# A change to a kernel

A Trainium2 kernel in Tile. Each change is traced through the code before it is run; then its result is given, and at the end why.

## The inputs

From the reference program:

~~~python
D_MODEL = 2048
BATCH = 1
SEQ = 256
DEPTH = 1
HEAD_DIM = 128
N_HEADS_TOTAL = D_MODEL // HEAD_DIM
N_HEADS_A = N_HEADS_TOTAL // 2
N_HEADS_B = N_HEADS_TOTAL - N_HEADS_A
DIFF_QK_DIM = HEAD_DIM // 2
WIDTH_A = N_HEADS_A * HEAD_DIM
WIDTH_B = N_HEADS_B * HEAD_DIM
MIX_WIDTH = WIDTH_A + WIDTH_B
IN_PROJ_WIDTH = 3 * WIDTH_A + 3 * WIDTH_B
DILATED_PATTERNS = ((128, 1), (512, 4), (2048, 16))
D_FF = -(-8 * D_MODEL // (3 * 256)) * 256
ROPE_THETA = 10000.0
RMS_EPS = 1e-6
Q_BLOCK = 128
CHUNK = 64
ROPE_THETA_2 = 500000.0
N_MEM = 256
EPS = 1e-6
MLA_HEADS = 8
MLA_NOPE = 128
MLA_ROPE = 64
MLA_V = 128
MLA_Q_LORA = 512
MLA_KV_LORA = 256
DSA_HEADS = 8
DSA_HEAD_DIM = 128
DSA_ROT = DSA_HEAD_DIM // 4
IDX_HEADS = 16
IDX_DIM = 64
IDX_ROT = IDX_DIM // 4
TOPK_MAX = 256
X_HEADS = 4
X_HEAD_DIM = 128
D_FF_2 = 4 * D_MODEL
MIX_WIDTH_2 = MLA_HEADS * MLA_V + DSA_HEADS * DSA_HEAD_DIM
D_IN = int(sum(IN_SPLITS))
_drawn_inputs = setup_inputs
def setup_inputs(seed=0):
    out = dict(first_inputs(seed))
    for name, value in second_inputs(seed + 1).items():
        if name != "x":
            out[name + "_2"] = value
    return out
def setup_inputs(seed=0):
    import zlib
    import numpy as np
    out = dict(_drawn_inputs(seed))
    spreads = {}
    factors = {'g_out_a': 2.715,
     'lambda_q1': 2.81,
     'lambda_k1': 8.0,
     'lambda_q2': 8.0,
     'g_subln_b': 3.432,
     'g_mix_2': 2.994,
     'g_cq_2': 8.0,
     'g_ckv_2': 8.0,
     'g_cross_2': 8.0,
     'g_mem_2': 8.0,
     'g_mlp_2': 9.739,
     'g_final_2': 7.868}
    for name, (base, spread) in spreads.items():
        noise = np.random.default_rng([zlib.crc32(name.encode()), seed]).standard_normal(out[name].shape)
        drawn = base * np.exp(spread * noise) if base else spread * noise
        out[name] = __import__('jax').numpy.asarray(drawn.astype(out[name].dtype))
    for name, factor in factors.items():
        out[name] = (out[name] * factor).astype(out[name].dtype)
    return out
~~~

## The kernel

This version passes the check below. Parts that the changes do not touch are left out, as marked.

~~~python
import math
from collections import deque
from contextlib import ExitStack, nullcontext
import numpy as np
import concourse.bass as bass
import concourse.tile as tile
from concourse import mybir
from concourse._compat import with_exitstack
F32 = mybir.dt.float32
F32R = mybir.dt.float32r
I32 = mybir.dt.int32
AF = mybir.ActivationFunctionType
ALU = mybir.AluOpType
AX = mybir.AxisListType
PSUM = bass.MemoryType.PSUM
D = 2048
OFF4 = 100
EPS = 1e-6
NEG = -1e30
LOW = -3e38
ADD, SUB, MUL, MAX, MIN = ALU.add, ALU.subtract, ALU.mult, ALU.max, ALU.min
# ... lines 22 to 29 stand in the diff
            per = max(1, 1024 // w)
            self.pieces = [list(range(a, min(a + per, nk))) for a in range(0, nk, per)]
        else:
            self.pieces = [None]
class Stream:
    def __init__(self, tc, rawp, hip, lop, bufs, ahead):
        self.tc, self.nc, self.rawp, self.hip, self.lop = tc, tc.nc, rawp, hip, lop
        self.items, self.flat = [], []
        self.loaded = self.split = self.held = 0
        self.bufs, self.ahead = bufs, ahead
    def add(self, item):
        item.pos = len(self.items)
        self.items.append(item)
        self.flat += [(item, i) for i in range(len(item.pieces))]
        item.last = len(self.flat) - 1
        return item
    def load(self):
        while self.held < self.bufs and self.loaded < len(self.items):
            it = self.items[self.loaded]
            self.loaded += 1
            self.held += 1
            it.raw = self.rawp.tile([128, it.nk, it.w], F32, name="raw")
            for dst, src in it.loads:
                self.nc.sync.dma_start(dst(it.raw), src)
    def upto(self, n):
        nc = self.nc
        self.load()
        while self.split < min(n, len(self.flat)):
            item, i = self.flat[self.split]
            if item.pos >= self.loaded:
# ... lines 60 to 66 stand in the diff
                continue
            ks = item.pieces[i]
            a, b = ks[0], ks[-1] + 1
            hi = self.hip.tile([128, b - a, item.w], F32R, name="hi")
            lo = self.lop.tile([128, b - a, item.w], F32R, name="lo")
            nc.scalar.copy(hi, item.raw[:, a:b])
            nc.vector.tensor_tensor(lo, item.raw[:, a:b], hi.bitcast(F32), op=SUB)
            for k in ks:
                item.parts.append((item.kts[k], hi[:, k - a], lo[:, k - a]))
            if i == len(item.pieces) - 1:
                self.held -= 1
                self.load()
    def use(self, item):
        self.upto(item.last + 1)
        assert len(item.parts) == item.nk
        self.upto(item.last + 1 + self.ahead)
        return item.parts
class Unit:
    def __init__(self, items, halves):
        self.items, self.halves = items, halves
@with_exitstack
def fused_blocks_kernel(ctx: ExitStack, tc: tile.TileContext, io, out):
    nc = tc.nc
    V, A, G, T = nc.vector, nc.scalar, nc.gpsimd, nc.tensor
    cst = ctx.enter_context(tc.tile_pool(name="cst", bufs=1))
    big = ctx.enter_context(tc.tile_pool(name="big", bufs=12))
    rawp = ctx.enter_context(tc.tile_pool(name="rawp", bufs=4))
    hip = ctx.enter_context(tc.tile_pool(name="hip", bufs=5))
    lop = ctx.enter_context(tc.tile_pool(name="lop", bufs=5))
    scr = ctx.enter_context(tc.tile_pool(name="scr", bufs=2))
    sml = ctx.enter_context(tc.tile_pool(name="sml", bufs=4))
    accp = ctx.enter_context(tc.tile_pool(name="accp", bufs=4, space=PSUM))
    mip = ctx.enter_context(tc.tile_pool(name="mip", bufs=4, space=PSUM))
    def b8(shape, name, dt=F32):
        return big.tile(shape, dt, name=name, tag="b8")
    def sc2(shape, name, dt=F32):
        return scr.tile(shape, dt, name=name, tag="s2", bufs=6)
    def sc1(shape, name):
        return scr.tile(shape, F32, name=name, tag="s1", bufs=7)
    def sm(n, name):
        return sml.tile([128, n], F32, name=name, tag="sm", bufs=24)
    def bank():
        return mip.tile([128, 512], F32, name="mi")
    S = Stream(tc, rawp, hip, lop, 4, 4)
    OFF1 = 200
    OFF2 = 200
    OFF3 = 200
    def wsrc(w, r0, nk, c0, n):
        return w[r0:r0 + 128 * nk, c0:c0 + n].rearrange("(k p) n -> p k n", p=128)
    def witem(w, kt0, nk, cols, kbase=0):
        wd = sum(n for _, n in cols)
        loads, o = [], 0
        for c0, n in cols:
# ... lines 120 to 122 left out
    def unit(w, k0, k1, cols, between=None):
        wd = sum(n for _, n in cols)
        step = min(2 if wd > 512 else 4, k1 - k0)
        items = []
        for kt in range(k0, k1, step):
            items.append(S.add(witem(w, kt, min(step, k1 - kt), cols)))
            if between:
                for it in between.pop(0) if between else []:
                    S.add(it)
        halves = [(a, min(512, wd - a)) for a in range(0, wd, 512)]
        return Unit(items, halves)
    def spread(extra, n):
        q, r = divmod(len(extra), n)
        res, i = [], 0
        for j in range(n):
            m = q + (1 if j < r else 0)
            res.append(extra[i:i + m])
# ... lines 140 to 170 stand in the diff
    for p in range(last + 1):
        n = -(-PANELS[p] // 2)
# ... lines 173 to 183 stand in the diff
        k0 = i * 8
        k1 = k0 + ffw[i][1] // 128
        return [unit(w, k0, k1, [(c * 1024, 1024)]) for c in range(2)]
    exf = spread(ada_gtf[1], 16)
    for i, (c0, n) in enumerate(ffw):
        u_gate.append(unit(io["w_gate"], 0, 16, [(c0, n)], exf[i * 4:i * 4 + 4]))
        if i:
            u_down.append(plan_down(io["w_down"], i - 1))
        u_up.append(unit(io["w_up"], 0, 16, [(c0, n)]))
    u_down.append(plan_down(io["w_down"], 5))
    w2 = io["w_in_2"]
    u2_c = unit(w2, 0, 16, [(0, 832), (4928, 80)])
    u2_qi = unit(w2, 0, 16, [(3904, 1024)])
    u2_q = unit(w2, 0, 16, [(832, 1024)])
    u2_k = unit(w2, 0, 16, [(1856, 1024)])
    u2_v = unit(w2, 0, 16, [(2880, 1024)])
    u2_qb = [unit(io["w_qb_2"], 0, 4, [(c, min(1024, 1536 - c))]) for c in (0, 1024)]
    u2_kvb = [unit(io["w_kvb_2"], 0, 2, [(c * 1024, 1024)]) for c in range(2)]
    u2_out = {h: [unit(io["w_out_2"], 8 * h, 8 * h + 8, [(c * 1024, 1024)]) for c in range(2)] for h in (1, 0)}
    u_mk = unit(io["w_k_cross_2"], 0, 16, [(0, 512)])
    u_xq = unit(io["w_q_cross_2"], 0, 16, [(0, 512)])
    u_mv = unit(io["w_v_cross_2"], 0, 16, [(0, 512)])
    u_xo = [unit(io["w_o_cross_2"], 0, 4, [(c * 1024, 1024)]) for c in range(2)]
    u_up2, u_down2 = [], []
    for i in range(8):
# ... lines 209 to 215 stand in the diff
            try:
                next(side[0])
                return
            except StopIteration:
                side.popleft()
    def drain(until=None):
# ... lines 222 to 227 stand in the diff
        for i, item in enumerate(u.items):
            parts = S.use(item)
            for c0, n in u.halves:
                for kt, wh, wl in parts:
                    first = kt == u.items[0].kts[0]
                    last = kt == u.items[-1].kts[-1]
                    for t in range(2):
                        if (c0, t) not in ps:
                            ps[c0, t] = accp.tile([128, 512], F32, name="acc")
                        p = ps[c0, t][:, :n]
                        T.matmul(p, xh(kt, t), wh[:, c0:c0 + n], start=first, stop=False)
                        T.matmul(p, xh(kt, t), wl[:, c0:c0 + n], start=False, stop=False)
                        T.matmul(p, xl(kt, t), wh[:, c0:c0 + n], start=False, stop=last)
                        debt[0] += rate
                        while debt[0] >= 1:
                            debt[0] -= 1
                            pump()
                if i == ni - 1:
                    for t in range(2):
                        evac(c0, n, t, ps[c0, t][:, :n])
            if pre and i in pre:
# ... lines 249 to 270 stand in the diff
    G.memset(mhalf, -0.5)
    def rstd_of(ss, n, width, name="rstd", pool=None):
        m = sm(n, name + "m")
        V.tensor_scalar(m, ss, 1.0 / width, EPS, op0=MUL, op1=ADD)
# ... lines 275 to 280 stand in the diff
    A.activation(sil, pt[:, :16], AF.Silu)
# ... lines 282 to 304 stand in the diff
        V.tensor_scalar(cb[:, 0:16], cb[:, 0:16], 1.0, None, op0=ADD)
        V.tensor_scalar(cb[:, 119:120], cb[:, 119:120], 1.0 - (0.8 - 0.6), None, op0=MUL)
        yield
        pf = sc2([4, 128], "pf")
        V.tensor_copy(pf, pi)
        ps = bank()
        T.transpose(ps[:, :4], pf, ident[:4, :4])
        pc = sm(4, "pc")
        V.tensor_copy(pc, ps[:, :4])
        ang = sc2([128, 192], "ang")
        for i in range(2):
            V.tensor_scalar(ang[:, i * 64:(i + 1) * 64], inv[:, :64], pc[:, i:i + 1], None, op0=MUL)
            V.tensor_scalar(ang[:, 128 + i * 32:160 + i * 32], inv[:, 64:], pc[:, 2 + i:3 + i], None, op0=MUL)
        yield
# ... lines 319 to 332 left out
        A.activation(kk, ang, AF.Sin, scale=0.5)
        V.tensor_tensor(kk, kk, kk, op=MUL)
# ... lines 335 to 339 left out
        V.tensor_reduce(ls, pr, axis=AX.X, op=ADD)
# ... lines 341 to 345 left out
    gmix, gcross, gmem, gmlp = (cb[:, 48 + 16 * i:64 + 16 * i] for i in range(4))
# ... lines 347 to 350 left out
        ps = bank()
# ... lines 352 to 354 left out
    P = [b8([128, 2, 1024], f"p{u}") for u in range(6)]
    def mod_parts(hi, lo, src, kts, gs, bs):
        for i in range(0, len(kts), 2):
            ps = bank()
            m = min(2, len(kts) - i)
            for j in range(m):
                kt = kts[i + j]
                for t in range(2):
                    T.transpose(ps[:, j * 256 + t * 128:j * 256 + (t + 1) * 128],
                                src[t][:, kt * 128:(kt + 1) * 128], ident)
            tm = sc2([128, 2, 256], "tm")
            for j in range(m):
                A.activation(tm[:, j], ps[:, j * 256:(j + 1) * 256], AF.Identity,
                             scale=gs(i + j), bias=bs(i + j))
            A.copy(hi[:, i:i + m], tm[:, :m])
            V.tensor_tensor(lo[:, i:i + m], tm[:, :m], hi[:, i:i + m].bitcast(F32), op=SUB)
    def gain_parts(hi, lo, ps, w, g):
        A.activation(hi, ps, AF.Copy, scale=g)
        V.scalar_tensor_tensor(lo, ps, g, hi.bitcast(F32), op0=MUL, op1=SUB)
    hpan = {}
    def panel(p):
        n, k = PANELS[p], kp[p]
        st = pan[p][0]
        ps = columns(st, 0, n)
        gs = sm(n, "gs")
        bs = sm(n, "bs")
        V.tensor_tensor(gs, ps[:, 0:n], bsc[:, k:k + n], op=ADD)
        V.tensor_tensor(gs, gs, gpa[:, k:k + n], op=MUL)
        ps = columns(st, 1, n)
        V.tensor_tensor(bs, ps[:, 0:n], bsh[:, k:k + n], op=ADD)
        if n <= 4:
            h = b8([128, 2, n, 256], "hpan", F32R)
            hi, lo = h[:, 0], h[:, 1]
        else:
            hi, lo = (b8([128, n, 256], "hpan", F32R) for _ in range(2))
# ... lines 390 to 395 stand in the diff
        off, step = tab
        cs = sincos[:, 0, off:off + w * step:step][:, None, :].to_broadcast([128, n, w])
        sn = sincos[:, 1, off:off + w * step:step][:, None, :].to_broadcast([128, n, w])
        for a, b in views:
            t1 = sc2([128, n, w], "rt1")
            t2 = sc2([128, n, w], "rt2")
            G.tensor_tensor(t1, b, sn, op=MUL)
            G.tensor_tensor(t2, a, sn, op=MUL)
            V.tensor_tensor(a, a, cs, op=MUL)
            V.tensor_tensor(b, b, cs, op=MUL)
            V.tensor_tensor(a, a, t1, op=SUB)
            V.tensor_tensor(b, b, t2, op=ADD)
# ... lines 408 to 412 left out
    def softmax(ps, bias, scale, den, tag="u"):
# ... lines 414 to 422 left out
        ps = bank()
# ... lines 424 to 429 left out
        ps = bank()
# ... lines 431 to 435 left out
        st = [dict() for _ in range(n)]
# ... lines 437 to 460 left out
    def score2(ps, qT, kT, start=True, stop=True):
        T.matmul(ps[:, 0:128], qT[:, 0:128], kT[:, 0:128], start=start, stop=stop)
        T.matmul(ps[:, 128:384], qT[:, 128:256], kT[:, 0:256], start=start, stop=stop)
    def tr_pair(srcs):
        ps = bank()
        for j, s in enumerate(srcs):
            T.transpose(ps[:, j * 128:(j + 1) * 128], s, ident)
        return ps
# ... lines 469 to 474 left out
    def attn_a():
# ... lines 476 to 487 left out
        def s2(h, st):
            st["pT"] = p_transpose(st["u"])
        def s3(h, st):
# ... lines 491 to 500 left out
    def attn_b():
# ... lines 502 to 527 left out
        def s2(h, st):
            st["pT"] = p_transpose(st["u"])
        def s3(h, st):
# ... lines 531 to 546 left out
    def lh(hi, lo, k0=0):
        return (lambda kt, t: hi[:, kt - k0, t * 128:(t + 1) * 128],
                lambda kt, t: lo[:, kt - k0, t * 128:(t + 1) * 128])
    ga, gb = attn_a(), attn_b()
    for p in range(last + 1):
        for u in range(6):
            def evac(c0, n, t, ps, u=u, p=p):
                dst = P[u][:, t, c0:c0 + n]
                if p == 0:
                    A.copy(dst, ps)
                else:
                    V.tensor_tensor(dst, ps, dst, op=ADD)
# ... lines 559 to 566 left out
    drain()
    mxA = [b8([128, 8, 256], f"mxA{i}", F32R) for i in range(2)]
    for _ in mix_parts(lambda h, t: P[0][:, t, h * 128:(h + 1) * 128], gouta, *mxA):
# ... lines 570 to 572 left out
    xh, xl = lh(*mxA)
    for c in range(2):
        def evac(c0, n, t, ps, c=c):
            A.copy(y[t][:, c * 1024 + c0:c * 1024 + c0 + n], ps)
        gemm(u_out[0][c], xh, xl, evac)
    drain()
    mxB = [b8([128, 8, 256], f"mxB{i}", F32R) for i in range(2)]
    for _ in mix_parts(lambda h, t: P[3][:, t, (h % 2) * 512 + (h // 2) * 128:(h % 2) * 512 + (h // 2) * 128 + 128],
                       gsub, *mxB):
# ... lines 582 to 585 left out
    def bcast_gate(st, c0, row_g, name):
        assert st["left"] == 0
        g = b8([128, D], name)
        G.dma_start(g, row_g.to_broadcast([128, D]))
        acc = st["acc"]
        acc = acc[:, 0]
        for j in range(4):
            br = sc2([1, 512], "brow")
            G.dma_start(br, io["b_ada"][:, c0 + j * 512:c0 + (j + 1) * 512])
            a = acc[0:1, j * 512:(j + 1) * 512]
            V.tensor_tensor(a, a, br, op=ADD)
        yield
        for j in range(4):
            ps = bank()
            T.matmul(ps, ones, acc[:, j * 512:(j + 1) * 512], start=True, stop=True)
            V.tensor_tensor(g[:, j * 512:(j + 1) * 512], ps, g[:, j * 512:(j + 1) * 512], op=MUL)
# ... lines 602 to 639 stand in the diff
        V.tensor_tensor(gs, ps[:, :16], bscf, op=ADD)
# ... lines 641 to 662 stand in the diff
    def hid_parts(i, nk):
        hid[i] = [b8([128, 8, 256], f"hid{j}", F32R) for j in range(2)]
        for k in range(0, nk, 2):
            ps = tr_pair([gh[i][:, t, (k + j) * 128:(k + j + 1) * 128] for j in range(2) for t in range(2)])
            h = hid[i][0][:, k:k + 2].rearrange("p a b -> p (a b)")
            A.copy(h, ps)
            V.tensor_tensor(hid[i][1][:, k:k + 2].rearrange("p a b -> p (a b)"), ps, h.bitcast(F32), op=SUB)
            yield
    def down(units, i, evac_of):
        xh, xl = lh(hid[i][0], hid[i][1], i * 8)
        for c in range(2):
            gemm(units[c], xh, xl, evac_of(c))
    def z_evac(i):
        def of(c):
            def evac(c0, n, t, ps):
                a = c * 1024 + c0
                dst = z[t][:, a:a + n]
                if i == 0:
                    A.copy(dst, ps)
# ... lines 682 to 688 stand in the diff
    for i, (f0, fn) in enumerate(ffw):
        gh[i] = b8([128, 2, 1024], "gh")
        def evac(c0, n, t, ps, i=i):
            A.activation(gh[i][:, t, c0:c0 + n], ps, AF.Silu)
        gemm(u_gate[i], hx, hl_, evac)
        drain()
        if i:
            down(u_down[i - 1], i - 1, z_evac(i - 1))
        def evac(c0, n, t, ps, i=i):
            d = gh[i][:, t, c0:c0 + n]
            V.tensor_tensor(d, ps, d, op=MUL)
        gemm(u_up[i], hx, hl_, evac)
        side.append(hid_parts(i, fn // 128))
# ... lines 702 to 710 stand in the diff
            for j in range(2):
                k = i + j
# ... lines 713 to 726 stand in the diff
    qi = b8([128, 2, 1024], "qi")
    T2 = 128
    cT = [b8([128, 6, 256], f"cT{j}", F32R) for j in range(2)]
    rc = sml.tile([128, 2, 2], F32, name="rc", bufs=1)
    kkT = sc2([128, 512], "kkT")
    krT, kiT = kkT[:, 0:256], kkT[:, 256:512]
    sco = sc1([128, 384], "sco")
    wi = sml.tile([128, 2, 16], F32, name="wi", bufs=1)
    def c_prep():
        ss = sm(4, "ssc").rearrange("p (m t) -> p m t", m=2)
        for t in range(2):
            square_sum(cq[:, t, 0:512], ss[:, 0, t:t + 1])
            square_sum(cq[:, t, 512:768], ss[:, 1, t:t + 1])
        for i, wd in enumerate((512, 256)):
# ... lines 741 to 761 left out
        ps = tr_pair([kd[:, t, a] for a in range(2) for t in range(2)])
# ... lines 763 to 767 left out
    drain()
# ... lines 769 to 792 left out
        V.tensor_tensor(sco, sco, b_chk, op=ADD)
# ... lines 794 to 807 left out
    drain()
# ... lines 809 to 816 left out
    drain()
    def qb_evac(base):
        def evac(c0, n, t, ps):
            a = base + c0
            for j in range(2):
                lo_, hi_ = max(a, j * 768), min(a + n, (j + 1) * 768)
                if lo_ < hi_:
                    A.activation(qm[j][:, t, lo_ - j * 768:hi_ - j * 768], ps[:, lo_ - a:hi_ - a], AF.Copy,
                                 scale=rc[:, 0, t:t + 1])
        return evac
    def dsa():
# ... lines 828 to 838 left out
        def s2(h, st):
            st["pT"] = p_transpose(st["u"])
        def s3(h, st):
# ... lines 842 to 852 left out
    for c in range(2):
        def evac(c0, n, t, ps, c=c):
            A.activation(kv[c][:, t, c0:c0 + n], ps, AF.Copy, scale=rc[:, 1, t:t + 1])
        gemm(u2_kvb[c], cx, cl, evac)
    drain()
# ... lines 858 to 860 left out
    def mla():
# ... lines 862 to 889 left out
        def s2(h, st):
            st["pT"] = p_transpose(st["u"])
        def s3(h, st):
# ... lines 893 to 896 left out
    def x_evac(c):
        def evac(c0, n, t, ps):
            a = c * 1024 + c0
            V.tensor_tensor(x[t][:, a:a + n], ps, x[t][:, a:a + n], op=ADD)
        return evac
    m2B = [b8([128, 8, 256], f"m2B{i}", F32R) for i in range(2)]
    for _ in mix_parts(lambda h, t: qd[:, t, h * 128:(h + 1) * 128], None, *m2B):
        pass
    side.append(mla())
    for c in range(2):
        gemm(u2_out[1][c], *lh(*m2B, 8), x_evac(c))
    drain()
    m2A = [b8([128, 8, 256], f"m2A{i}", F32R) for i in range(2)]
    for _ in mix_parts(lambda h, t: qm[h // 4][:, t, (h % 4) * 192:(h % 4) * 192 + 128], None, *m2A):
# ... lines 911 to 924 stand in the diff
    def mem_prep():
        for half in range(2):
            mt = b8([128, 2, 1024], "memrow")
            G.dma_start(mt, io["mem_2"][0, :, half * 1024:(half + 1) * 1024].rearrange("(t p) n -> p t n", p=128))
            for t in range(2):
                square_sum(mt[:, t], ssm4[:, t * 2 + half:t * 2 + half + 1])
            yield
            for i in range(0, 8, 2):
                ps = tr_pair([mt[:, t, (i + j) * 128:(i + j + 1) * 128] for j in range(2) for t in range(2)])
                for j in range(2):
                    gain_parts(memT[half][0][:, i + j], memT[half][1][:, i + j], ps[:, j * 256:(j + 1) * 256], 256,
                               gmem[:, half * 8 + i + j:half * 8 + i + j + 1])
                yield
        s2 = sm(2, "s2")
        V.tensor_reduce(s2, ssm4.rearrange("p (t h) -> p t h", h=2), axis=AX.X, op=ADD)
        m = sm(2, "mm")
        V.tensor_scalar(m, s2, 1.0 / D, EPS, op0=MUL, op1=ADD)
# ... lines 942 to 948 stand in the diff
    kvm = b8([128, 2, 1024], "kvm")
    kmT = kvm[:, 0].rearrange("p (h m) -> p h m", h=4)
    vm = kvm[:, 1].rearrange("p (t n) -> p t n", t=2)
    hT = new_hT("hc")
    side.append(x_parts(hT, gcross))
    mh, ml = (lambda kt, t: memT[kt // 8][0][:, kt % 8, t * 128:(t + 1) * 128],
              lambda kt, t: memT[kt // 8][1][:, kt % 8, t * 128:(t + 1) * 128])
    def evac(c0, n, t, ps):
        A.activation(vm[:, t], ps, AF.Copy, scale=rmem[:, t:t + 1])
    gemm(u_mk, mh, ml, evac)
    drain()
    rcx = rstd4(ssc, "rcx")
    def km_parts():
        for hh in range(0, 4, 2):
            ps = tr_pair([vm[:, t, (hh + j) * 128:(hh + j + 1) * 128] for j in range(2) for t in range(2)])
            V.tensor_copy(kmT[:, hh:hh + 2].rearrange("p a b -> p (a b)"), ps)
            yield
    side.append(km_parts())
# ... lines 967 to 973 stand in the diff
        sc = 128 ** -0.5
        def s0(h, st):
            c = slice(h * 128, (h + 1) * 128)
            ps = bank()
            for t in range(2):
                T.transpose(ps[:, t * 128:(t + 1) * 128], xq[:, t, c], ident)
            st["q"] = sc2([128, 256], "qk")
            A.copy(st["q"], ps[:, :256])
        def s1(h, st):
            ps = bank()
            for t in range(2):
                T.matmul(ps[:, t * 256:(t + 1) * 256], st["q"][:, t * 128:(t + 1) * 128], kmT[:, h],
                         start=True, stop=True)
            m = sm(2, "mx")
# ... lines 988 to 994 left out
        def s2(h, st):
# ... lines 996 to 998 left out
        def s3(h, st):
            c = slice(h * 128, (h + 1) * 128)
            ps = bank()
            for t in range(2):
                for k in range(2):
                    T.matmul(ps[:, t * 128:(t + 1) * 128], st["pT"][:, (t * 2 + k) * 128:(t * 2 + k + 1) * 128],
                             vm[:, k, c], start=(k == 0), stop=(k == 1))
            plain_out(ps, st["den"], [xq[:, t, c] for t in range(2)])
        yield from pipeline(4, [s0, s1, s2, s3], (0, 1, 2, 6))
    side.append(cross())
    def evac(c0, n, t, ps):
        A.activation(vm[:, t], ps, AF.Copy, scale=rmem[:, t:t + 1])
    gemm(u_mv, mh, ml, evac, rate=0.25)
    drain()
    oT = [b8([128, 4, 256], f"oT{j}", F32R) for j in range(2)]
    for h in range(0, 4, 2):
        ps = tr_pair([xq[:, t, (h + j) * 128:(h + j + 1) * 128] for j in range(2) for t in range(2)])
# ... lines 1016 to 1037 stand in the diff
        if i:
# ... lines 1039 to 1052 stand in the diff
    d = s[:, None] - s[None, :]
    cnt = ((d >= 0) & (d <= 128)).astype(np.float64)
    cnt += (d >= 0) & (d % 4 == 0)
    cnt += (d >= 0) & (d % 16 == 0)
    dil = np.where(cnt > 0, np.log(np.maximum(cnt, 1)) * 128 ** 0.5, NEG)
    cau = np.where(d >= 0, 0.0, NEG)
    chk = np.where(s[None, :] // 64 <= s[:, None] // 64, 0.0, NEG)
    rows = [ident]
    for b in (dil, cau, chk):
        rows.append(np.concatenate([b[:128, :128], b[128:]], axis=1))
    for theta, half in ((10000.0, 64), (500000.0, 32)):
        e = -np.arange(half, dtype=np.float32) / np.float32(half)
        rows.append(np.broadcast_to(theta ** e.astype(np.float64), (128, half)))
    return np.ascontiguousarray(np.concatenate(rows, axis=1).astype(np.float32))
def kernel(**inputs):
# ... lines 1068 to 1093 left out
    io = {n: nc.dram_tensor(n, v.shape, _mybir.dt.from_np(v.dtype), kind="ExternalInput").ap()
# ... lines 1095 to 1100 left out
~~~

## The check

Each version is built for the chip and then run in the instruction-level simulator with its race detector on. The run must end, and the outputs must be finite and agree with the reference within bounds. A version can fail by a data race, a semaphore race, a deadlock, NaN or inf, wrong values, a read of memory that it has not written, or a refusal by the build. The simulator fills memory that was never written with NaN and refuses most reads of bytes that still belong to an earlier tile. Tile gives a tile its slot at its first write; tiles of one tag take their slots in the order in which the code first writes them, while other ready work may be reordered; a deadlock over slots is found when the kernel is built.

## Change 1, to the kernel above

~~~diff
--- before.py
+++ after.py
@@ -22,8 +22,8 @@
 def prio(tc, off):
     return tc.high_priority(off) if off else nullcontext()
 class Item:
-    def __init__(self, loads, nk, w, kts=None, fold=None):
-        self.loads, self.nk, self.w, self.kts, self.fold = loads, nk, w, kts, fold
+    def __init__(self, loads, nk, w, kts=None, fold=None, prio=0):
+        self.loads, self.nk, self.w, self.kts, self.fold, self.prio = loads, nk, w, kts, fold, prio
         self.raw = None
         self.parts = []
         if fold is None:
@@ -60,7 +60,7 @@
                 return
             self.split += 1
             if item.fold is not None:
-                with prio(self.tc, -OFF4):
+                with prio(self.tc, item.prio):
                     item.fold(item.raw)
                 self.held -= 1
                 self.load()
@@ -140,31 +140,33 @@
             i += m
         return res
     sil = cst.tile([128, 16], F32, name="sil")
-    def folds(dests, n):
-        st = {"acc": None, "left": 16 * len(dests)}
+    def folds(dests, n, prio=0):
+        st = {"acc": None, "left": 16}
         items = []
-        nk = min(8, 2048 // n)
-        for d, c0 in enumerate(dests):
-            for kt in range(0, 16, nk):
-                m = min(nk, 16 - kt)
-                def fold(raw, d=d, kt=kt, m=m):
-                    if st["acc"] is None:
-                        st["acc"] = b8([128, len(dests), n], "ada")
-                    acc = st["acc"][:, d]
-                    st["left"] -= m
-                    for k in range(m):
-                        s = sil[:, kt + k:kt + k + 1]
-                        if kt + k == 0:
-                            V.tensor_scalar(acc, raw[:, k], s, None, op0=MUL)
-                        else:
-                            V.scalar_tensor_tensor(acc, raw[:, k], s, acc, op0=MUL, op1=ADD)
-                items.append(Item([(lambda raw: raw, wsrc(io["w_ada"], kt * 128, m, c0, n))], m, n, fold=fold))
+        m = len(dests)
+        nk = max(1, 2048 // (m * n))
+        for kt in range(0, 16, nk):
+            def fold(raw, kt=kt):
+                if st["acc"] is None:
+                    st["acc"] = b8([128, m, n], "ada")
+                acc = st["acc"].rearrange("p m n -> p (m n)")
+                st["left"] -= nk
+                for k in range(nk):
+                    s = sil[:, kt + k:kt + k + 1]
+                    if kt + k == 0:
+                        V.tensor_scalar(acc, raw[:, k], s, None, op0=MUL)
+                    else:
+                        V.scalar_tensor_tensor(acc, raw[:, k], s, acc, op0=MUL, op1=ADD)
+            items.append(Item([(lambda raw, d=d: raw[:, :, d * n:d * n + n], wsrc(io["w_ada"], kt * 128, nk, c0, n))
+                               for d, c0 in enumerate(dests)], nk, m * n, fold=fold, prio=prio))
         return st, items
     PANELS = (4, 6, 6)
     kp = [sum(PANELS[:p]) for p in range(len(PANELS) + 1)]
     last = len(PANELS) - 1
     pan = [folds([D + kp[p] * 128, kp[p] * 128], PANELS[p] * 128) for p in range(last + 1)]
-    ada_gta, ada_scf, ada_shf, ada_gtf = (folds([i * D], D) for i in (2, 4, 3, 5))
+    ada_gta, ada_scf, ada_shf, ada_gtf = (folds([i * D], D, -OFF4) for i in (2, 4, 3, 5))
+    EARLY = 16
+    late = ada_gta[1] + ada_scf[1] + ada_shf[1]
     for it in pan[0][1]:
         S.add(it)
     u_in = []
@@ -173,11 +175,12 @@
         if p < last:
             ex = spread(pan[p + 1][1], 6 * n - 3) + [[]] * 3
         else:
-            ex = spread(ada_gta[1], 6 * n)
+            ex = spread(late[:EARLY], 6 * n)
         u_in.append([unit(io["w_in"], kp[p], kp[p + 1], [(u * 1024, 1024)], ex[u * n:u * n + n]) for u in range(6)])
-    ex = spread(ada_scf[1] + ada_shf[1], 15) + [[]]
-    u_out = [[unit(io["w_out"], 8 * h, 8 * h + 8, [(c * 1024, 1024)], ex[h * 8 + c * 4:h * 8 + c * 4 + 4])
-              for c in range(2)] for h in range(2)]
+    ex = spread(late[EARLY:], 15) + [[]]
+    u_out = [[unit(io["w_out"], 8 * h, 8 * h + 8, [(c, n)], ex[e:e + 4 * n // 1024]) for c, n, e in cuts]
+             for h, cuts in enumerate((((0, 1024, 0), (1024, 1024, 4)),
+                                       ((0, 1024, 8), (1024, 512, 12), (1536, 512, 14))))]
     ffw = [(i * 1024, min(1024, 5632 - i * 1024)) for i in range(6)]
     u_gate, u_up, u_down = [], [], []
     def plan_down(w, i):
@@ -209,7 +212,7 @@
         u_up2.append(unit(io["w_up_2"], 0, 16, [(i * 1024, 1024)]))
         if i:
             u_down2.append([unit(io["w_down_2"], (i - 1) * 8, i * 8, [(c * 1024, 1024)]) for c in range(2)])
-    u_down2.append([unit(io["w_down_2"], 56, 64, [(c * 1024, 1024)]) for c in range(2)])
+    u_down2.append([unit(io["w_down_2"], 56, 64, [(c, n)]) for c, n in ((0, 1024), (1024, 512), (1536, 512))])
     side = deque()
     def pump():
         while side:
@@ -222,6 +225,20 @@
         while side and (until is None or until in side):
             pump()
     debt = [0.0]
+    def gemm_rows(u, xh, xl, evac):
+        parts = []
+        for item in u.items:
+            S.upto(item.last + 1)
+            parts += item.parts
+        for t in range(2):
+            for c0, n in u.halves:
+                p = accp.tile([128, 512], F32, name="acc")[:, :n]
+                for i, (kt, wh, wl) in enumerate(parts):
+                    T.matmul(p, xh(kt, t), wh[:, c0:c0 + n], start=(i == 0), stop=False)
+                    T.matmul(p, xh(kt, t), wl[:, c0:c0 + n], start=False, stop=False)
+                    T.matmul(p, xl(kt, t), wh[:, c0:c0 + n], start=False, stop=(i == len(parts) - 1))
+                evac(c0, n, t, p)
+        S.upto(u.items[-1].last + 1 + S.ahead)
     def gemm(u, xh, xl, evac, rate=1.0, pre=None):
         ps = {}
         ni = len(u.items)
@@ -249,22 +266,13 @@
                 pre[i]()
     CW = 128 + 3 * 384 + 96
     consts = cst.tile([128, CW], F32, name="consts")
-    A.dma_start(consts[:, 0:128], io["consts"][:, 0:128])
     va = sc2([64, 128], "va")
-    A.dma_start(va, io["vecs_a"])
+    nc.sync.dma_start(va, io["vecs_a"])
+    nc.sync.dma_start(consts[:, 0:128], io["consts"][:, 0:128])
     ident = consts[:, 0:128]
     b_dil, b_cau, b_chk = (consts[:, 128 + i * 384:128 + (i + 1) * 384] for i in range(3))
     inv = consts[:, 128 + 3 * 384:]
     xs = [b8([128, D], f"xs{t}") for t in range(2)]
-    for t in range(2):
-        A.dma_start(xs[t], io["x"][0, t * 128:(t + 1) * 128])
-    A.dma_start(consts[:, 128:], io["consts"][:, 128:])
-    vb = sc2([120, 128], "vb")
-    A.dma_start(vb, io["vecs_b"])
-    pi = sc2([4, 128], "pi", I32)
-    A.dma_start(pi, io["pos"])
-    lamv = sc2([128, 256], "lamv")
-    A.dma_start(lamv, io["lam"].to_broadcast([128, 256]))
     ones = cst.tile([128, 128], F32, name="ones")
     G.memset(ones, 1.0)
     mhalf = cst.tile([128, 8], F32, name="mhalf")
@@ -275,6 +283,8 @@
         r = pool.tile([128, n], F32, name=name) if pool else sm(n, name)
         G.tensor_tensor(r, m, mhalf[:, :n], op=ALU.pow)
         return r
+    warm = sm(1, "warm")
+    A.activation(warm, mhalf[:, 0:1], AF.Silu)
     pt = bank()
     T.transpose(pt[:, :64], va, ident[:64, :64])
     ca = cst.tile([128, 64], F32, name="ca")
@@ -282,23 +292,25 @@
     V.tensor_copy(ca, pt[:, :64])
     gpa, bsc, bsh = ca[:, 16:32], ca[:, 32:48], ca[:, 48:64]
     V.tensor_scalar(bsc, bsc, 1.0, None, op0=ADD)
+    S.load()
+    for t in range(2):
+        nc.sync.dma_start(xs[t], io["x"][0, t * 128:(t + 1) * 128])
     def square_sum(src, acc, junk=None):
         if junk is None:
             junk = sc2([128, 1024], "junk", mybir.dt.bfloat16)[:, :src.shape[-1]]
         A.activation(junk, src, AF.Square, accum_out=acc)
-    ssx = sm(4, "ssx")
-    for t in range(2):
-        for j in range(2):
-            square_sum(xs[t][:, j * 1024:(j + 1) * 1024], ssx[:, t * 2 + j:t * 2 + j + 1])
-    ssx2 = sm(2, "ssx2")
-    V.tensor_reduce(ssx2, ssx.rearrange("p (t j) -> p t j", t=2), axis=AX.X, op=ADD)
-    rx = rstd_of(ssx2, 2, D)
-    for t in range(2):
-        V.tensor_scalar(xs[t], xs[t], rx[:, t:t + 1], None, op0=MUL)
     cb = cst.tile([128, 120], F32, name="cb")
     sincos = cst.tile([128, 2, 192], F32, name="sincos")
     neglam = cst.tile([128, 1], F32, name="neglam")
     def setup_rest():
+        A.dma_start(consts[:, 128:], io["consts"][:, 128:])
+        vb = sc2([120, 128], "vb")
+        A.dma_start(vb, io["vecs_b"])
+        pi = sc2([4, 128], "pi", I32)
+        A.dma_start(pi, io["pos"])
+        lamv = sc2([128, 256], "lamv")
+        A.dma_start(lamv, io["lam"].to_broadcast([128, 256]))
+        yield
         ps = bank()
         T.transpose(ps[:, :120], vb, ident[:120, :120])
         V.tensor_copy(cb, ps[:, :120])
@@ -390,6 +402,15 @@
         mod_parts(hi, lo, xs, [k + i for i in range(n)], lambda i: gs[:, i:i + 1], lambda i: bs[:, i:i + 1])
         hpan[p] = hi, lo
     S.upto(len(pan[0][1]))
+    ssx = sm(4, "ssx")
+    for t in range(2):
+        for j in range(2):
+            square_sum(xs[t][:, j * 1024:(j + 1) * 1024], ssx[:, t * 2 + j:t * 2 + j + 1])
+    ssx2 = sm(2, "ssx2")
+    V.tensor_reduce(ssx2, ssx.rearrange("p (t j) -> p t j", t=2), axis=AX.X, op=ADD)
+    rx = rstd_of(ssx2, 2, D)
+    for t in range(2):
+        V.tensor_scalar(xs[t], xs[t], rx[:, t:t + 1], None, op0=MUL)
     panel(0)
     side.append(setup_rest())
     def rope_ops(views, tab, t0, w, n):
@@ -602,38 +623,38 @@
             yield
         st["g"] = g
     side.append(bcast_gate(ada_gta[0], 2 * D, io["g_post_attn"], "gta"))
-    sso = sml.tile([128, 2, 4], F32, name="sso", bufs=1)
+    def row_stats(name):
+        return [sml.tile([128, 4], F32, name=f"{name}{t}", bufs=1) for t in range(2)]
+    sso = row_stats("sso")
     xh, xl = lh(*mxB, 8)
-    for c in range(2):
+    for i, c in enumerate((0, 1024, 1536)):
         def evac(c0, n, t, ps, c=c):
-            a = c * 1024 + c0
+            a = c + c0
             with prio(tc, OFF2):
                 V.tensor_tensor(y[t][:, a:a + n], ps, y[t][:, a:a + n], op=ADD)
-                square_sum(y[t][:, a:a + n], sso[:, t, a // 512:a // 512 + 1])
+                square_sum(y[t][:, a:a + n], sso[t][:, a // 512:a // 512 + 1])
                 V.tensor_tensor(y[t][:, a:a + n], y[t][:, a:a + n], ada_gta[0]["g"][:, a:a + n], op=MUL)
-        gemm(u_out[1][c], xh, xl, evac)
-    drain()
-    def post_norm(ssq, yy):
-        s2 = sm(2, "pns")
-        V.tensor_reduce(s2, ssq, axis=AX.X, op=ADD)
-        r = rstd_of(s2, 2, D, "rpn")
-        ssn = sm(4, "ssn").rearrange("p (m t) -> p m t", m=2)
-        for j in range(2):
-            for t in range(2):
-                c = slice(j * 1024, (j + 1) * 1024)
-                V.scalar_tensor_tensor(x[t][:, c], yy[t][:, c], r[:, t:t + 1], x[t][:, c], op0=MUL, op1=ADD)
-                square_sum(x[t][:, c], ssn[:, t, j:j + 1])
-        s3 = sm(2, "pns3")
-        V.tensor_reduce(s3, ssn, axis=AX.X, op=ADD)
-        return rstd_of(s3, 2, D, "rpn2", pool=cst)
-    def ffn_prep(hT):
-        r2 = post_norm(sso, y)
-        yield
+        if i == 2:
+            drain()
+        (gemm_rows if i == 2 else gemm)(u_out[1][i], xh, xl, evac)
+    def post_norm(ssq, yy, t, name):
+        s2 = sm(1, "pns")
+        V.tensor_reduce(s2, ssq[t], axis=AX.X, op=ADD)
+        r = rstd_of(s2, 1, D, "rpn")
+        ssn = sm(2, "ssn")
         for j in range(2):
             c = slice(j * 1024, (j + 1) * 1024)
-            A.activation(y[0][:, c], x[0][:, c], AF.Copy, scale=r2[:, 0:1])
-            V.tensor_scalar(y[1][:, c], x[1][:, c], r2[:, 1:2], None, op0=MUL)
-        yield
+            V.scalar_tensor_tensor(x[t][:, c], yy[t][:, c], r, x[t][:, c], op0=MUL, op1=ADD)
+            square_sum(x[t][:, c], ssn[:, j:j + 1])
+        s3 = sm(1, "pns3")
+        V.tensor_reduce(s3, ssn, axis=AX.X, op=ADD)
+        return rstd_of(s3, 1, D, f"{name}{t}", pool=cst)
+    def tr_row(src, k, t):
+        return tr_pair([src[t][:, (k + j) * 128:(k + j + 1) * 128] for j in range(4)]).rearrange(
+            "p (j n) -> p j n", j=4)
+    def part(hT, k, t):
+        return [h[k // 8][:, k % 8:k % 8 + 4, t * 128:(t + 1) * 128] for h in hT]
+    def ffn_mod():
         gs = sml.tile([128, 16], F32, name="gsf", bufs=1)
         bs = sml.tile([128, 16], F32, name="bsf", bufs=1)
         ps = columns(ada_scf[0], 0, 16)
@@ -641,22 +662,32 @@
         V.tensor_tensor(gs, gs, gpf, op=MUL)
         ps = columns(ada_shf[0], 0, 16)
         V.tensor_tensor(bs, ps[:, :16], bshf, op=ADD)
-        yield
-        for i in range(0, 16, 2):
-            mod_parts(hT[0][i // 8][:, i % 8:i % 8 + 2], hT[1][i // 8][:, i % 8:i % 8 + 2], y, [i, i + 1],
-                      lambda j, i=i: gs[:, i + j:i + j + 1], lambda j, i=i: bs[:, i + j:i + j + 1])
-            yield
+        return gs, bs
+    def ffn_prep(hT, gs, bs, t):
+        r2 = post_norm(sso, y, t, "rff")
+        for j in range(2):
+            c = slice(j * 1024, (j + 1) * 1024)
+            V.tensor_scalar(y[t][:, c], x[t][:, c], r2, None, op0=MUL)
+        for k in range(0, 16, 4):
+            ps = tr_row(y, k, t)
+            tm = sc2([128, 4, 128], "tm")
+            for j in range(4):
+                A.activation(tm[:, j], ps[:, j], AF.Identity, scale=gs[:, k + j:k + j + 1], bias=bs[:, k + j:k + j + 1])
+            hi, lo = part(hT, k, t)
+            A.copy(hi, tm)
+            V.tensor_tensor(lo, tm, hi.bitcast(F32), op=SUB)
     def lh2(hT):
         return (lambda kt, t: hT[0][kt // 8][:, kt % 8, t * 128:(t + 1) * 128],
                 lambda kt, t: hT[1][kt // 8][:, kt % 8, t * 128:(t + 1) * 128])
     def new_hT(name):
         return [[b8([128, 8, 256], f"{name}{i}{j}", F32R) for j in range(2)] for i in range(2)]
     hT = new_hT("hf")
+    mod = ffn_mod()
     with prio(tc, OFF1):
-        for _ in ffn_prep(hT):
-            pass
+        for t in range(2):
+            ffn_prep(hT, *mod, t)
     z = [b8([128, D], f"z{t}") for t in range(2)]
-    ssz = sml.tile([128, 2, 4], F32, name="ssz", bufs=1)
+    ssz = row_stats("ssz")
     hx, hl_ = lh2(hT)
     gh = {}
     hid = {}
@@ -682,7 +713,7 @@
                 else:
                     V.tensor_tensor(dst, ps, dst, op=ADD)
                 if i == 5:
-                    square_sum(dst, ssz[:, t, a // 512:a // 512 + 1])
+                    square_sum(dst, ssz[t][:, a // 512:a // 512 + 1])
                     V.tensor_tensor(dst, dst, ada_gtf[0]["g"][:, a:a + n], op=MUL)
             return evac
         return of
@@ -702,9 +733,9 @@
     drain()
     for _ in bcast_gate(ada_gtf[0], 5 * D, io["g_post_ffn"], "gtf"):
         pass
-    down(u_down[5], 5, z_evac(5))
-    with prio(tc, OFF3):
-        r2x = post_norm(ssz, z)
+    xh, xl = lh(hid[5][0], hid[5][1], 40)
+    gemm(u_down[5][0], xh, xl, z_evac(5)(0))
+    gemm_rows(u_down[5][1], xh, xl, z_evac(5)(1))
     def x_parts(hT, g):
         for i in range(0, 16, 2):
             ps = tr_pair([x[t][:, (i + j) * 128:(i + j + 1) * 128] for j in range(2) for t in range(2)])
@@ -713,14 +744,22 @@
                 gain_parts(hT[0][k // 8][:, k % 8], hT[1][k // 8][:, k % 8], ps[:, j * 256:(j + 1) * 256], 256,
                            g[:, k:k + 1])
             yield
+    def x_row(hT, g, t):
+        for k in range(0, 16, 4):
+            ps = tr_row(x, k, t)
+            hi, lo = part(hT, k, t)
+            for j in range(4):
+                gain_parts(hi[:, j], lo[:, j], ps[:, j], 128, g[:, k + j:k + j + 1])
     hT = new_hT("h2")
+    r2x = []
     with prio(tc, OFF3):
-        for _ in x_parts(hT, gmix):
-            pass
+        for t in range(2):
+            r2x.append(post_norm(ssz, z, t, "r2x"))
+            x_row(hT, gmix, t)
     hx, hl_ = lh2(hT)
     def proj_evac(dst):
         def evac(c0, n, t, ps):
-            A.activation(dst[:, t, c0:c0 + n], ps, AF.Copy, scale=r2x[:, t:t + 1])
+            A.activation(dst[:, t, c0:c0 + n], ps, AF.Copy, scale=r2x[t])
         return evac
     cq = b8([128, 2, 1024], "cq")
     gemm(u2_c, hx, hl_, proj_evac(cq))
@@ -911,14 +950,17 @@
         pass
     def x_stats_evac(c, ssq):
         def evac(c0, n, t, ps):
-            a = c * 1024 + c0
+            a = int(c * 1024) + c0
             V.tensor_tensor(x[t][:, a:a + n], ps, x[t][:, a:a + n], op=ADD)
-            square_sum(x[t][:, a:a + n], ssq[:, t, a // 512:a // 512 + 1])
+            square_sum(x[t][:, a:a + n], ssq[t][:, a // 512:a // 512 + 1])
         return evac
     def rstd4(ssq, name):
-        s2 = sm(2, "r4")
-        V.tensor_reduce(s2, ssq, axis=AX.X, op=ADD)
-        return rstd_of(s2, 2, D, name, pool=cst)
+        r = []
+        for t in range(2):
+            s2 = sm(1, "r4")
+            V.tensor_reduce(s2, ssq[t], axis=AX.X, op=ADD)
+            r.append(rstd_of(s2, 1, D, f"{name}{t}", pool=cst))
+        return r
     memT = [[b8([128, 8, 256], f"mem{i}{j}", F32R) for j in range(2)] for i in range(2)]
     ssm4 = sml.tile([128, 4], F32, name="ssm4", bufs=1)
     rmem = sml.tile([128, 2], F32, name="rmem", bufs=1)
@@ -942,7 +984,7 @@
         G.tensor_tensor(rmem, m, mhalf[:, :2], op=ALU.pow)
         yield
     side.append(mem_prep())
-    ssc = sml.tile([128, 2, 4], F32, name="ssc4", bufs=1)
+    ssc = row_stats("ssc4")
     for c in range(2):
         gemm(u2_out[0][c], *lh(*m2A), x_stats_evac(c, ssc))
     drain()
@@ -967,7 +1009,7 @@
     hx, hl_ = lh2(hT)
     xq = b8([128, 2, 512], "xq")
     def evac(c0, n, t, ps):
-        A.activation(xq[:, t, c0:c0 + n], ps, AF.Copy, scale=rcx[:, t:t + 1])
+        A.activation(xq[:, t, c0:c0 + n], ps, AF.Copy, scale=rcx[t])
     gemm(u_xq, hx, hl_, evac)
     drain()
     def cross():
@@ -1016,22 +1058,23 @@
         hi = oT[0][:, h:h + 2].rearrange("p a b -> p (a b)")
         A.copy(hi, ps)
         V.tensor_tensor(oT[1][:, h:h + 2].rearrange("p a b -> p (a b)"), ps, hi.bitcast(F32), op=SUB)
-    ssm = sml.tile([128, 2, 4], F32, name="ssm", bufs=1)
-    for c in range(2):
-        gemm(u_xo[c], *lh(*oT), x_stats_evac(c, ssm))
+    ssm = row_stats("ssm")
+    gemm(u_xo[0], *lh(*oT), x_stats_evac(0, ssm))
+    gemm_rows(u_xo[1], *lh(*oT), x_stats_evac(1, ssm))
+    hT = new_hT("hm")
+    with prio(tc, OFF3):
+        for t in range(2):
+            x_row(hT, gmlp, t)
     rmx = rstd4(ssm, "rmx")
-    hT = new_hT("hm")
-    for _ in x_parts(hT, gmlp):
-        pass
     hx, hl_ = lh2(hT)
-    ssf = sml.tile([128, 2, 4], F32, name="ssf", bufs=1)
+    ssf = row_stats("ssf")
     gfin = b8([128, D], "gfin")
     G.dma_start(gfin, io["g_final_2"].to_broadcast([128, D]))
     for i in range(8):
         gh[i] = b8([128, 2, 1024], "gh2")
         def evac(c0, n, t, ps, i=i):
             d = gh[i][:, t, c0:c0 + n]
-            A.activation(d, ps, AF.Relu, scale=rmx[:, t:t + 1])
+            A.activation(d, ps, AF.Relu, scale=rmx[t])
             G.tensor_tensor(d, d, d, op=MUL)
         gemm(u_up2[i], hx, hl_, evac)
         drain()
@@ -1039,14 +1082,24 @@
             down(u_down2[i - 1], i - 1, x_evac)
         side.append(hid_parts(i, 8))
     drain()
-    down(u_down2[7], 7, lambda c: x_stats_evac(c, ssf))
+    o = [b8([128, D], f"o{t}") for t in range(2)]
+    def last_evac(c):
+        stats = x_stats_evac(c, ssf)
+        def evac(c0, n, t, ps):
+            a = int(c * 1024) + c0
+            stats(c0, n, t, ps)
+            V.tensor_tensor(o[t][:, a:a + n], x[t][:, a:a + n], gfin[:, a:a + n], op=MUL)
+        return evac
+    xh, xl = lh(hid[7][0], hid[7][1], 56)
+    for i, c in enumerate((0, 1, 1.5)):
+        (gemm_rows if i == 2 else gemm)(u_down2[7][i], xh, xl, last_evac(c))
     rf = rstd4(ssf, "rf")
-    for j in range(2):
-        for t in range(2):
-            c = slice(j * 1024, (j + 1) * 1024)
-            o = b8([128, 1024], "o")
-            V.scalar_tensor_tensor(o, x[t][:, c], rf[:, t:t + 1], gfin[:, c], op0=MUL, op1=MUL)
-            nc.sync.dma_start(out[0, t * 128:(t + 1) * 128, c], o)
+    for t in range(2):
+        a, b = slice(0, 1024), slice(1024, D)
+        V.tensor_scalar(o[t][:, a], o[t][:, a], rf[t], None, op0=MUL)
+        nc.sync.dma_start(out[0, t * 128:(t + 1) * 128, a], o[t][:, a])
+        A.activation(o[t][:, b], o[t][:, b], AF.Copy, scale=rf[t])
+        A.dma_start(out[0, t * 128:(t + 1) * 128, b], o[t][:, b])
 def _consts():
     ident = np.eye(128, dtype=np.float32)
     s = np.arange(256)
~~~

### Trace

1. Hunks in order.
 - `Item` gets `prio`, and `upto` uses `item.prio` around folds.
 - `folds` puts both destinations in one raw tile; touches tags `raw` and `b8`, and `left`.
 - The plan gets `EARLY`, `late`, a three-way `u_out[1]` and a three-way `u_down2[7]`.
 - `gemm_rows` is new: `accp` banks, `hip`/`lop` slots.
 - Setup DMAs move to `nc.sync` or into `setup_rest`; `warm` is added; the x statistics move after `S.upto`.
 - Row statistics become two `[128, 4]` tiles; `post_norm` and `rstd4` work per row half.
 - `ffn_mod`, `tr_row`, `part` and `x_row` are new; `r2x`, `rcx`, `rmx`, `rf` become lists.
 - The tail writes `o` in the last evacuation.

2. `prio` as a name. Does the parameter shadow the function where it is called? Inside `folds` it is an int, but no `prio(...)` call stands there. `Stream.upto` calls the module function, and `item.prio == 0` gives `nullcontext()`. Closed.

3. Folds. Panel 0: m=2, n=512, `nk = 2048 // 1024 = 2`, 8 items, raw `[128,2,1024]`, 8 KiB. Panels 1 and 2: n=768, nk=1, raw `[128,1,1536]`, 16 items. Single-destination folds: n=2048, nk=1, 16 items of 8 KiB. `left` starts at 16 and falls by nk: 8×2 or 16×1, reaching 0. The two DMAs fill `raw[:, :, 0:n]` and `raw[:, :, n:2n]`, so `raw[:, k]` is fully written before the multiply. `acc` viewed as `p (m n)` has the matching width, and kt=0, k=0 writes it without reading. `kt` is bound as a default; `nk` does not vary. The accumulator keeps its `[128, m, n]` shape, which `acc[:, 0]` in `bcast_gate` uses. The body of `columns` is left out.

4. Is every fold done before its consumer? `late[:16]` is exactly the gta list, spread over 18 places in panel 2, so it finishes before `bcast_gate` asserts `left == 0`. The other 32 items go over `ex[0..14]`, with `ex[15]` empty. The units take 0–3, 4–7, 8–11, 12–13 and 14–15. The last unit is 512 wide: step 4, two items, two lists popped. `ex[14]` lies before its second weight item, which `gemm_rows` forces, so scf and shf are complete before `ffn_mod`.

5. `gemm_rows` and weight slots. It keeps all parts alive until the second row half. How many pieces against 5 slots?
 - `u_out[1][2]`: 2 items, nk=4, w=512, `per=2`, so 4 pieces.
 - `u_down[5][1]`: 512 rows, 2 items, nk=2, w=1024, `per=1`, so 4 pieces.
 - `u_xo[1]`: 4 pieces.
 - `u_down2[7][2]`: 8 row tiles at 512, so 4 pieces.
 All fit in 5. The four further pieces requested by the closing `S.upto` come after the matmuls that free the slots. Could `upto` return early for want of a raw load? Each split lowers `held` and calls `load()`, so the first unsplit item is always loaded. No slot cycle.

6. `gemm_rows` in PSUM. Each (t, half) gets its own `acc` tile, at most four per unit, in four banks. `start` is only on i=0 and `stop` only on the last product, so each bank holds one open group. The Trainium skill states that `first_mm` clears bits over the whole bank; each group is alone in its bank, so no partial sum is lost.

7. Side work. `gemm_rows` never pumps. At `u_out[1][2]` a `drain()` precedes it. Is `ada_gta[0]["g"]` set by the first evacuation of `u_out[1][0]`? Three items pump 8 each, 24 steps, before the last item, and the gate generator is alone in the queue after the preceding `drain()`. At the other three uses the queue was drained.

8. Setup reordering. `va` and `consts[:, 0:128]` are loaded before the transpose using them. `xs` loads precede `square_sum` and the scaling, and both precede `panel(0)`. `mhalf` is memset before `warm` reads it. `consts[:, 128:]`, `vb`, `pi` and `lamv` are written in the first step of `setup_rest`; `inv` and `vb` are read after its yield. Does anything read `b_dil`, `cb` or `sincos` earlier? `panel` uses only `ca` slices. The attention generators' queueing is in left-out lines; the deque runs its head to exhaustion, and the printed code appends `setup_rest` first. In tag `s2`, `lamv` was already held from the start in the passing version, so the six slots carry no longer chain.

9. Row statistics. Columns `a // 512` are 0, 1, 2, 3 for a = 0, 512, 1024, 1536, including c=1.5 through `int(1.5*1024) = 1536`. `sso`, `ssz`, `ssc`, `ssm` and `ssf` all receive four columns per t before the reduce. `r2x[t]`, `rcx[t]`, `rmx[t]` and `rf[t]` are `[128, 1]` per-partition scalars. Their `cst` tiles carry explicit, different names (`r2x0`, `r2x1`), so both live together; the default tag follows the name. Growth is a few hundred bytes.

10. `x_row`/`ffn_prep`. k = 0, 4, 8, 12 gives `k % 8` of 0 or 4, so `part` spans rows 0–3 or 4–7 of an 8-row tile, and t picks 128 columns. All 16×256 columns of hi and lo are written after both t. `tr_row` fills exactly 512 columns of one bank. `tm` is `[128,4,128]`, 2 KiB, within the `s2` size. The PSUM readers are V and A, never G.

11. `b8` slots (12). First row of h2: x 2, z 2, h2 4, making 8 whose lives overlap necessarily; `hid` and the gate end with earlier instructions. For hf: x 2, y 2, hf 4, plus a gtf accumulator from the look-ahead, 9. At the tail: x 2, gfin 1, hid 2, o 2, with hm 4 already read by the last up projection, at most 11. No wait depends on a later write.

12. Tail. `stats` updates x, then `o = x * gfin` over the same columns; every quarter of both rows is written. The two halves are scaled by `rf[t]` in place and sent from `sync` and `A`. The DMAs read what V and A wrote, so Tile adds the waits.

13. Weighing: no fault followed to failure. The riskiest new access is `gemm_rows` holding a whole unit's split weights; the four-piece units against `bufs=5` close it. Residual doubt lies in left-out lines and in whole tiles passed as scalars. The forecast is that the version passes.

Verdict before the run: it passes the check (chance of passing: 84 in 100).

### Result

The version passed the check.

## Why change 1 passed

A near version deadlocked:

~~~text
DeadlockException: Deadlock detected!
Tile rpn2_9270 (needed by I-9271, InstTensorTensor from kernel.py::284) is waiting for a slot of tag 'rpn2' (without tag= or offset=, a tile's tag is its name) of pool 'cst' (bufs=1); all of that tag's slots are held by rpn2_9199.
Tile hi_9618 (needed by I-9620, InstTensorCopy from kernel.py::72) is waiting for a slot of tag 'hi' (without tag= or offset=, a tile's tag is its name) of pool 'hip' (bufs=5); all of that tag's slots are held by hi_9535, hi_9539, hi_9569, hi_9573, hi_9614.
[cut]
~~~

From that version to this one:

~~~diff
--- before.py
+++ after.py
@@ -638,5 +638,5 @@
             drain()
         (gemm_rows if i == 2 else gemm)(u_out[1][i], xh, xl, evac)
-    def post_norm(ssq, yy, t):
+    def post_norm(ssq, yy, t, name):
         s2 = sm(1, "pns")
         V.tensor_reduce(s2, ssq[t], axis=AX.X, op=ADD)
@@ -649,5 +649,5 @@
         s3 = sm(1, "pns3")
         V.tensor_reduce(s3, ssn, axis=AX.X, op=ADD)
-        return rstd_of(s3, 1, D, "rpn2", pool=cst)
+        return rstd_of(s3, 1, D, f"{name}{t}", pool=cst)
     def tr_row(src, k, t):
         return tr_pair([src[t][:, (k + j) * 128:(k + j + 1) * 128] for j in range(4)]).rearrange(
@@ -665,5 +665,5 @@
         return gs, bs
     def ffn_prep(hT, gs, bs, t):
-        r2 = post_norm(sso, y, t)
+        r2 = post_norm(sso, y, t, "rff")
         for j in range(2):
             c = slice(j * 1024, (j + 1) * 1024)
@@ -755,5 +755,5 @@
     with prio(tc, OFF3):
         for t in range(2):
-            r2x.append(post_norm(ssz, z, t))
+            r2x.append(post_norm(ssz, z, t, "r2x"))
             x_row(hT, gmix, t)
     hx, hl_ = lh2(hT)
@@ -960,5 +960,5 @@
             s2 = sm(1, "r4")
             V.tensor_reduce(s2, ssq[t], axis=AX.X, op=ADD)
-            r.append(rstd_of(s2, 1, D, name, pool=cst))
+            r.append(rstd_of(s2, 1, D, f"{name}{t}", pool=cst))
         return r
     memT = [[b8([128, 8, 256], f"mem{i}{j}", F32R) for j in range(2)] for i in range(2)]
~~~

The easiest place to break was the row split of the norm scales. `r2x` now holds two `[128, 1]` tiles from `pool=cst`, whose `bufs=1`, and `proj_evac` reads both through `scale=r2x[t]` in `u2_c`'s gemm and, as the deadlock implies, in later projections whose calls are left out. `return rstd_of(s3, 1, D, f"{name}{t}", pool=cst)` keeps it right: without `tag=`, a tile's tag is its name, a rule the message itself states, so `r2x0` and `r2x1` each own a slot.

The near version passed the fixed name `"rpn2"`. Its message shows `rpn2_9270`, needed by I-9271 (the `pow` on `G`), waiting while `rpn2_9199` holds the only slot. Likely these are the t=1 and t=0 scales of `r2x`. The first is released only after the last projection that reads it, but `u2_c`'s t=1 evacuation needs the second. Its two t=1 `accp` banks then stay held, while the t=0 banks can be evacuated with the first scale; the next projection needs all four banks (two halves by two rows), so its matmuls cannot finish, and `hi_9618` finds all five `hi` slots held. The message is cut, so the bank part of this chain is inferred.

`ffn_prep` alone would survive one name, because each scale is last read before the next row's is written. `rstd4` returns two scales as well, and for `rmx`, which all eight `u_up2` gemms read, its `f"{name}{t}"` prevents the same fault; that case was not run separately.

On a chip. No chip run of this version is shown, and a pass in the simulator leaves that open.

The trace in hindsight. The forecast was right. Step 9 decided it: "so both live together; the default tag follows the name" is the rule that the near version broke. Step 13 ranks `gemm_rows` as riskiest, which no run shown here isolates; step 5's four pieces in each of four units against five slots recount correctly. One detail is false: step 5 says that each split lowers `held` and calls `load()`, but the printed code does so only for a fold or for an item's last piece; its conclusion stands, because `held` counts the loaded items that are not fully split, and `load()` fills it up again each time an item is finished. Also recounted: 24 pumps before the last item in step 7, and seven tail tiles plus four of `hm`, 11, in step 11. Step 7 rests on left-out lines for the queue's contents, step 8 for generator order and `columns`, and step 11 for the allocation of `x`. The pass settles, for the build and simulator only, the doubts about whole `[128, 1]` tiles as scalars and about slot chains.

To carry over. When one tile is split into per-row tiles in a `bufs=1` pool, check that rows live at the same time get different tags (without `tag=`, different names) or a `bufs=` of their own that covers them, and follow the first tile to its last reader, not just to the next call.
